# A change to a kernel

A Trainium2 kernel in raw Bass. Each change is traced through the code before it is run; then its result is given, and at the end why.

## The inputs

From the reference program:

~~~python
D_MODEL = 1024
BATCH = 1
SEQ = 128
DEPTH = 4
DEC_BATCH = 1
DEC_SEQ = 256
PAST_LEN = 128
GRID_W = 64
N_MIXERS = 4
Q_BLOCK = 128
RMS_EPS = 1e-6
ROPE_THETA = 10000.0
NEG_INF = -1e30
D_FF = 2816
FFN_RES = 0.5
N_MOD = 9
HEAD_DIM = 64
A_HEADS = 16
A_KV_HEADS = 4
A_WINDOW = 128
B_HEADS = 16
B_KV_HEADS = 4
C_HEADS = 16
C_Q_RANK = 384
C_KV_RANK = 256
C_NOPE = 64
C_ROPE = 32
C_V = 64
C_QK = C_NOPE + C_ROPE
D_HEADS = 16
NA_ROWS = 8
NA_COLS = 16
NA_QCOLS = 16
NA_KCOLS = 2 * NA_COLS
N_A = (DEPTH + 3) // 4
N_B = (DEPTH + 2) // 4
N_C = (DEPTH + 1) // 4
N_D = DEPTH // 4
kernel_name = 'hybrid_diffusion_interleaved_step'
~~~

The reference program's inputs, by name, type and shape:

~~~text
x_prompt: float32 [1, 128, 1024]
x_sample: float32 [1, 256, 1024]
cache_a_k: float32 [1, 1, 128, 4, 64]
cache_a_v: float32 [1, 1, 128, 4, 64]
cache_b_k: float32 [1, 1, 128, 4, 64]
cache_b_v: float32 [1, 1, 128, 4, 64]
cache_c_kv: float32 [1, 1, 128, 256]
cache_c_krope: float32 [1, 1, 128, 32]
cache_d_k: float32 [1, 1, 128, 16, 64]
cache_d_v: float32 [1, 1, 128, 16, 64]
c: float32 [1, 1024]
c_ctx: float32 [1024]
mod_w: float32 [4, 1024, 9216]
mod_b: float32 [4, 9216]
norm_ff1: float32 [4, 1024]
norm_mix: float32 [4, 1024]
norm_ff2: float32 [4, 1024]
ff1_w_gu: float32 [4, 1024, 5632]
ff1_w_down: float32 [4, 2816, 1024]
ff2_w_gu: float32 [4, 1024, 5632]
ff2_w_down: float32 [4, 2816, 1024]
a_w_qkv: float32 [1, 1024, 1536]
a_q_norm: float32 [1, 64]
a_k_norm: float32 [1, 64]
a_sink: float32 [1, 16]
a_w_o: float32 [1, 1024, 1024]
b_w_qkv: float32 [1, 1024, 1536]
b_q_norm: float32 [1, 64]
b_k_norm: float32 [1, 64]
b_w_o: float32 [1, 1024, 1024]
c_w_down: float32 [1, 1024, 672]
c_q_lnorm: float32 [1, 384]
c_kv_lnorm: float32 [1, 256]
c_w_uq: float32 [1, 384, 1536]
c_w_ukv: float32 [1, 256, 2048]
c_q_norm: float32 [1, 96]
c_k_norm: float32 [1, 96]
c_w_o: float32 [1, 1024, 1024]
d_w_qkv: float32 [1, 1024, 3072]
d_q_norm: float32 [1, 64]
d_k_norm: float32 [1, 64]
d_rpb: float32 [1, 16, 15, 31]
d_w_o: float32 [1, 1024, 1024]
~~~

## The kernel

This version passes the check below. Parts that the changes do not touch are left out, as marked.

~~~python
from contextlib import ExitStack
import numpy as np
import concourse.bass as bass
from concourse import mybir
ALU = mybir.AluOpType
ACT = mybir.ActivationFunctionType
AX = mybir.AxisListType
F32 = mybir.dt.float32
F32R = mybir.dt.float32r
P = 128
D = 1024
KD = D // P
N_CTX = 128
N_LAT = 256
N_TOK = N_CTX + N_LAT
TT = N_TOK // P
# ... lines 17 to 23 left out
HD = 64
# ... lines 25 to 29 left out
C_Q_RANK, C_KV_RANK, C_ROPE, C_NOPE = 384, 256, 32, 64
# ... lines 31 to 49 left out
C_BANKS = ((0, 1, 2), (3, 4, 5))
# ... lines 51 to 66 left out
B_S = (0, 2)
B_PT = (4, 5)
B_O = 6
B_P = 7
PAIRS = HEADS // 2
OWN_PAIRS = {"A": 8, "B": 8, "C": 4, "D": 8}
BATCHES = 2 * PAIRS
GROUPS = {"A": 4, "B": 4, "C": 8, "D": 8}
HPG = {"A": 4, "B": 4, "C": 2, "D": 2}
KVPG = {"A": 1, "B": 1, "C": 2, "D": 2}
# ... lines 77 to 80 left out
def chunk_base():
    per = {"F": GU_STEPS + DN_STEPS, "A": 4 + WO_STEPS, "B": 4 + WO_STEPS,
# ... lines 83 to 107 left out
def proj_bank(kind, g, t):
    if kind == "C" and g == 2:
        return (B_P, B_O)[t % 2]
    if t == 1 and (g == 2 or kind == "D" and g == 3):
        return B_O
    return (t, (B_PT[1], B_O, B_PT[0], B_P)[t] if kind == "C" else (B_P, B_O, B_WARM)[t % 3], B_P)[min(g, 2)]
def per_pair(kind):
    return HPG[kind] // 2
SPREAD = (((0, 0, 6, True),), ((0, 6, KD, False), (1, 0, 4, True)),
          ((1, 4, KD, False), (2, 0, 2, True)), ((2, 2, KD, True),))
def fills(kind, b):
    g, i = divmod(b, 2 * per_pair(kind))
    if b >= BATCHES or g + 2 >= GROUPS[kind]:
# ... lines 121 to 125 left out
def chunks_split(kind, b):
    g, i = divmod(b, 2 * per_pair(kind))
    if b >= BATCHES or i != (3 if per_pair(kind) == 2 else 0):
# ... lines 129 to 142 left out
class Count:
    def __init__(self, sem, start=0):
        self.sem, self.n, self.at = sem, start, {}
    def mark(self, key, times=1):
        self.at[key] = self.n
        self.n += times
    def after(self, key, i=0):
        return self.at[key] + i + 1
class Chain:
    def __init__(self, eng, s):
        self.eng, self.sem, self.base, self.per, self.i, self.local = eng, s, 0, 0, None, 0
# ... lines 154 to 156 left out
    def link(self, ins):
        ins.then_inc(self.sem, 1)
        self.local += 1
        self.eng.wait_ge(self.sem, self.value())
# ... lines 161 to 165 left out
def qkt_types(kind, p):
    if kind in "AB":
# ... lines 168 to 171 left out
def build(nc, a, out):
    with ExitStack() as ctx:
        def sb(name, shape, dt=F32):
            return ctx.enter_context(nc.sbuf_tensor(name, shape, dt))[:]
        def sem(name):
            return ctx.enter_context(nc.semaphore(name))
        ps = ctx.enter_context(nc.psum_tensor("ps", [P, 8, 512], F32))[:]
        x = sb("x", [P, KD, N_TOK])
        h_room = [sb(f"h_{what}", [P, KD * N_ROW + ROOM_LO], F32R) for what in ("hi", "lo")]
# ... lines 181 to 187 left out
        ident = sb("ident", [P, P])
        ones = sb("ones", [P, P])
# ... lines 190 to 215 left out
        boot_rows_ready = sem("boot_rows_ready")
        boot_turned = sem("boot_turned")
        mod_in = sem("mod_in")
        slab_used = sem("slab_used")
        act_ready = Count(sem("act_ready"), 2)
        x_updated = Count(sem("x_updated"), 2)
        sq_ready = Count(sem("sq_ready"))
        ssq_ready = Count(sem("ssq_ready"), 1)
        silu_ready = Count(sem("silu_ready"))
        act_hi_ready = Count(sem("act_hi_ready"))
        prod_ready = Count(sem("prod_ready"))
        a_ready = Count(sem("a_ready"))
        u_ready = Count(sem("u_ready"), 2)
        rbc_ready = Count(sem("rbc_ready"))
        shift_hi_ready = Count(sem("shift_hi_ready"))
        stats_made = Count(sem("stats_made"))
        ms_ready = Count(sem("ms_ready"))
        rstd_ready = Count(sem("rstd_ready"))
        rbc_made = Count(sem("rbc_made"))
        xr_ready = Count(sem("xr_ready"))
        h_hi_ready = Count(sem("h_hi_ready"))
        h_ready = Count(sem("h_ready"))
        proj_made = Count(sem("proj_made"))
# ... lines 239 to 244 stand in the diff
        qn_ready = Count(sem("qn_ready"))
        qkt_made = Count(sem("qkt_made"))
        qkt_ready = Count(sem("qkt_ready"))
        s_made = Count(sem("s_made"))
        max_ready = Count(sem("max_ready"))
        sink_shifted = Count(sem("sink_shifted"))
        exp_ready = Count(sem("exp_ready"))
        p_scaled = Count(sem("p_scaled"))
        pt_made = Count(sem("pt_made"))
        pt_ready = Count(sem("pt_ready"))
        o_made = Count(sem("o_made"))
        ot_hi_ready = Count(sem("ot_hi_ready"))
        ot_ready = Count(sem("ot_ready"))
        wo_half = Count(sem("wo_half"))
        c_raw_ready = sem("c_raw_ready")
        c_kv_made = sem("c_kv_made")
        c_q_made = sem("c_q_made")
        c_q_sq_ready = sem("c_q_sq_ready")
        c_q_ms_ready = Count(sem("c_q_ms_ready"))
        c_q_rs_ready = Count(sem("c_q_rs_ready"))
        c_rstd_ready = Count(sem("c_rstd_ready"))
        c_norm_ready = Count(sem("c_norm_ready"))
        c_t_made = sem("c_t_made")
# ... lines 268 to 277 left out
        sq_ready.mark(-1, KD)
        ssq_ready.mark(-1, KD)
        for s in range(N_STAGE):
            kind = stage_kind(s)
            n_chunks = CB[s + 1] - CB[s]
            w_split_hi.mark(s, n_chunks)
            w_split_lo.mark(s, n_chunks)
            w_used.mark(s, n_chunks)
            if kind == "F":
                for c in (act_ready, a_ready, u_ready, silu_ready, act_hi_ready, prod_ready):
                    c.mark(s, GU_STEPS)
                rbc_ready.mark(s)
                shift_hi_ready.mark(s)
            else:
                if kind == "C":
                    for key in ("q ms", "q", "kv ms", "kr", "kv"):
                        c_norm_ready.mark(key)
                    for c in (c_rstd_ready, c_q_ms_ready, c_q_rs_ready):
                        c.mark("q ms")
                    c_rstd_ready.mark("kv ms")
                    for g in range(GROUPS[kind]):
                        kr_scaled.mark((s, g))
                        c_rotated.mark((s, g))
                if kind in "AB":
                    gains_made.mark(s)
                for g in range(GROUPS[kind]):
                    proj_made.mark((s, g), proj_tiles(kind) - 1)
                    raw_ready.mark((s, g), proj_tiles(kind))
# ... lines 306 to 311 stand in the diff
                for p in range(PAIRS):
                    types = len(qkt_types(kind, p))
                    qkt_made.mark((s, p), types)
                    qkt_ready.mark((s, p), types)
                    for i in range(2):
                        for c in (s_made, max_ready, sink_shifted, exp_ready, p_scaled, o_made):
                            if c is not sink_shifted or kind == "A":
                                c.mark((s, p, i))
                        pt_made.mark((s, p, i), 2)
                        pt_ready.mark((s, p, i), 2)
                    ot_hi_ready.mark((s, p))
                    ot_ready.mark((s, p))
                wo_half.mark(s, WO_STEPS)
                for g in range(GROUPS[kind]):
                    n_kv += 32 if kind != "C" or g == 0 else 0
                    kv_sent[s, g] = n_kv
            kv_sent[s] = n_kv
            for c in (x_updated, sq_ready):
                c.mark(s, KD)
            ssq_ready.mark(s, KD if stage_kind(s + 1) == "F" else KD - 1)
            for c in (ms_ready, rstd_ready, rbc_made, stats_made):
                c.mark(s)
            for c in (xr_ready, h_hi_ready, h_ready):
                if kind != "F":
                    c.mark(s, 2 * KD)
                elif c is not xr_ready:
                    c.mark(s, KD)
        tiles = {}
        for kind in "FABCD":
            with ExitStack() as own:
                def part(name, shape, dt=F32):
                    return own.enter_context(nc.sbuf_tensor(f"{kind}_{name}", shape, dt))[:]
                v = tiles[kind] = {}
                if kind == "F":
# ... lines 346 to 348 left out
                    v["act"] = [part(f"act_{what}", [P, KF * N_TOK + 120], F32R) for what in ("hi", "lo")]
# ... lines 350 to 353 left out
                nh = HPG[kind] + KVPG[kind]
# ... lines 355 to 359 left out
                if kind == "C":
                    v["qraw"] = [part(f"qraw{i}", [P, TT, 2, C_QK]) for i in range(2)]
                    v["kraw"] = [part(f"kraw{i}", [P, 4, 2, C_NOPE]) for i in range(2)]
                    v["qn"] = part("qn", [P, 4, 4, C_QK])
# ... lines 364 to 399 left out
                else:
                    v["raw"] = [part(f"raw{i}", [P, TT, QKV_W]) for i in range(4)]
                    v["nrm"] = part("nrm", [P, TT, nh * HD])
                    v["qn"] = part("qn", [P, TT, (HPG[kind] + 2) * HD])
                    v["g"] = part("g", [P, nh * HD])
                    v["qt"] = rbc[:, 0:N_TOK].unsqueeze(1)
                    v["kt"] = part("kt", [P, 1, N_TOK])
                    v["ck"] = part("ck", [P, KV_HEADS if kind in "AB" else HEADS // 2, N_PAST])
                    v["cv"] = part("cv", [P, (KV_HEADS if kind in "AB" else HEADS) * HD])
# ... lines 409 to 411 left out
                    if kind in "AB":
                        v["rope"] = part("rope", [P, 2, nh * HD])
                        v["cos"] = part("cos", [P, 2, HD])
                        v["sin"] = part("sin", [P, 2, HD])
                        v["cg"] = part("cg", [P, 2, nh * HD])
                        v["sg"] = part("sg", [P, 2, nh * HD])
                    if kind == "A":
# ... lines 419 to 442 left out
        mixer_loads = {
            "A": ["g", "cos", "sin", "mask", "sink", "ck", "cv"],
# ... lines 445 to 449 left out
        for kind in "ABCD":
# ... lines 451 to 453 left out
        scale_of = {"A": HD ** -0.5, "B": HD ** -0.5, "C": C_QK ** -0.5, "D": HD ** -0.5}
        n_down = {"A": 0, "B": 0, "C": 2, "D": 0}
# ... lines 456 to 474 left out
        def _(sp):
            def load_w(n, par, dst_w, src):
                sp.wait_ge(w_split_lo.sem, n + par + 1)
                sp.dma_start(w_raw[par][:, 0:dst_w], src).then_inc(w_landed[par], 16)
# ... lines 479 to 489 left out
            sp.dma_start(ident[:], a["ident"]).then_inc(consts_in, 16)
# ... lines 491 to 499 left out
            for s in range(N_STAGE):
# ... lines 501 to 519 left out
                else:
                    for c in range(CB[s + 1] - CB[s]):
                        src, n = chunk_src(s, c)
                        load_w(CB[s] + c - c % 2, c % 2, n, src)
# ... lines 524 to 532 left out
        def _(pool):
            pool.memset(ones[:], 1.0).then_inc(pool_step, 1)
            pool.memset(neghalf[:], -0.5).then_inc(pool_step, 1)
            pool.wait_ge(pool_step, 2)
            def power(dst, src, ready, key, done):
                pool.wait_ge(ready.sem, ready.after(key))
                n = src.shape[1]
                pool.tensor_tensor(dst, src, neghalf[:, 0:n], ALU.pow).then_inc(done.sem, 1)
            for s in range(N_STAGE):
# ... lines 542 to 548 left out
                for name in mixer_loads[kind]:
                    dst = v[name][:, 3, :] if name == "kr" else v[name][:]
                    pool.dma_start(dst, a[f"{kind.lower()}_{name}"]).then_inc(mixer_in, 16)
                def load_bias(g):
                    if g >= 2:
                        pool.wait_ge(max_ready.sem, max_ready.after((s, g - 2, 1)))
                    for rl in range(2):
                        for h in range(2):
                            src = a["d_rpb"]
                            at = ((2 * g + h) * RPB_R + 5 - rl) * RPB_W
                            pool.dma_start(v["bias"][g % 2][GRID_W * rl:GRID_W * (rl + 1), h],
                                           bass.AP(tensor=src.tensor, offset=src.offset + at,
                                                   ap=[[1, GRID_W], [RPB_W, 6], [1, GRID_W]])
                                           ).then_inc(bias_in[g % 2], 16)
                def rotate(g):
                    raw = v["raw"][g % 4][:, 1:TT, 0:(HPG[kind] + KVPG[kind]) * HD]
# ... lines 565 to 567 left out
                    for e in range(2):
                        ins = pool.tensor_tensor(v["rope"].rearrange(pair, two=2)[:, :, :, e],
                                                 raw.rearrange(pair, two=2)[:, :, :, 1 - e],
                                                 v["sg"].rearrange(pair, two=2)[:, :, :, e], ALU.mult)
                    ins.then_inc(rope_ready.sem, 1)
# ... lines 573 to 575 left out
                if kind == "C":
                    for c, key in enumerate(("q ms", "kv ms")):
                        power(v["crs"][:, c, :], v["cms"][:, c, :], c_norm_ready, key, c_rstd_ready)
                    pool.wait_ge(c_norm_ready.sem, c_norm_ready.after("kv"))
                    pool.wait_ge(mixer_in, n_loads[kind])
                    for name, src in (("new_c_kv", v["cdn"][:, 0, C_Q_RANK:C_Q_RANK + C_KV_RANK]),
                                      ("new_c_krope", v["cdn"][:, 0, C_Q_RANK + C_KV_RANK:C_DOWN])):
                        pool.dma_start(out[name], src).then_inc(kv_out, 16)
                for g in range(GROUPS[kind]):
                    nh = {"A": 15, "B": 15, "C": 14, "D": 12}[kind]
                    at = 0
                    if kind == "C" and g == 0:
                        at = 2 * TT
                        power(v["hrs"][0][:, 0:at], v["hms"][:, 0:at], c_q_ms_ready, "q ms", c_q_rs_ready)
                    if kind in "AB":
                        rotate(g)
                    power(v["hrs"][g % len(v["hrs"])][:, at:nh], v["hms"][:, at:nh], hms_ready, (s, g), hrs_ready)
                    if kind == "C":
                        if g == 0:
                            pool.wait_ge(c_krr_ready, 1)
                        else:
                            pool.wait_ge(qkt_made.sem, qkt_made.after((s, g - 1), 3))
                        pool.wait_ge(hrs_ready.sem, hrs_ready.after((s, g)))
                        r = v["hrs"][g % 2][:, 2 * TT:nh].rearrange("p (t h) -> p t h", h=2).unsqueeze(3)
# ... lines 600 to 605 stand in the diff
                        kw = KVPG[kind] * HD
                        pool.wait_ge(qn_ready.sem, qn_ready.after((s, g)))
                        key = v["kout"][:] if kind == "D" else v["qn"][:, 0, HPG[kind] * HD:HPG[kind] * HD + kw]
                        pool.dma_start(out[f"new_{kind.lower()}_k"][:, g * kw:(g + 1) * kw], key).then_inc(kv_out, 16)
                        pool.dma_start(out[f"new_{kind.lower()}_v"][:, g * kw:(g + 1) * kw],
                                       v["raw"][g % 4][:, 0, QKV_W - kw:QKV_W]).then_inc(kv_out, 16)
            pool.wait_ge(kv_out, kv_sent[N_STAGE - 1])
        @block.tensor
        def _(pe):
            chain = Chain(pe, pe_step)
            pe.sem_inc(w_used.sem, 2)
            def stay_busy(n, bank):
# ... lines 618 to 623 stand in the diff
                    mm = pe.matmul(ps[:, B_NORM, t:t + 1], ssq[:, t * P:(t + 1) * P], ones[:, 0:1],
                                   start=True, stop=True)
                mm.then_inc(stats_made.sem, 1)
            def mixer_stats(s):
                pe.wait_ge(ssq_ready.sem, ssq_ready.after(s - 1, KD - 2))
                for t in range(TT):
                    pe.matmul(ps[:, t, 0:1], ssq[:, t * P:(t + 1) * P], ones[:, 0:1], start=True, stop=False)
                pe.matmul(ps[:, B_WARM, 0:2 * P].rearrange("p (b c) -> p b c", b=2), ones[:],
                          ident[:].unsqueeze(1).to_broadcast([P, 2, P]), start=True, stop=True)
                pe.wait_ge(sq_ready.sem, sq_ready.after(s - 1, KD - 1))
                for t in range(TT):
                    mm = pe.matmul(ps[:, t, 0:1], sq[1][:, t * P:(t + 1) * P], ones[:, 0:1], start=False, stop=True)
                mm.then_inc(stats_made.sem, 1)
            def broadcast(s):
                pe.wait_ge(rstd_ready.sem, rstd_ready.after(s))
                for t in range(TT):
                    mm = pe.transpose(ps[:, B_NORM, t * P:(t + 1) * P], rstd[:, t:t + 1].to_broadcast([P, P]), ident[:])
                mm.then_inc(rbc_made.sem, 1)
            def gu_first(s):
                h_hi, h_lo = input_of(s)
                pe.wait_ge(w_split_lo.sem, w_split_lo.after(s, 0))
                w = [q[0][:, 0:GU_CHUNK].rearrange("p (k u c) -> p k u c", k=KD, u=2) for q in (w_hi, w_lo)]
                for k in range(KD):
# ... lines 647 to 723 left out
                pe.wait_ge(w_split_hi.sem, w_split_hi.after(s, c))
                pe.wait_ge(w_split_lo.sem, w_split_lo.after(s, c))
                for k in range(KD):
                    for t in range(proj_tiles(kind)):
                        if t < 2:
                            pe.wait_ge(h_ready.sem, h_ready.after(s, 2 * k + t))
                        project(s, 0, t, (k,))
            def turn_qk(s, p, types):
                kind = stage_kind(s)
                v = tiles[kind]
                g = p // per_pair(kind)
                if kind != "C":
                    pe.wait_ge(qn_ready.sem, qn_ready.after((s, g)))
                elif "q" in types:
                    pe.wait_ge(c_rotated.sem, c_rotated.after((s, g)))
                    if p == 0:
                        pe.wait_ge(raw_ready.sem, raw_ready.after((s, 1), 2))
                else:
                    pe.wait_ge(qn_ready.sem, qn_ready.after((s, g)))
                    pe.wait_ge(kr_scaled.sem, kr_scaled.after((s, g)))
                if p >= 2:
                    pe.wait_ge(pt_ready.sem, pt_ready.after((s, p - 2, 1), 1))
                for i, (what, n, w) in enumerate(qkt_types(kind, p)):
# ... lines 747 to 752 stand in the diff
                        for t in range(4 if what == "k" else TT):
                            src = v["qn"][:, t, 2 + n, :] if what == "k" else v["qraw"][g % 2][:, t, n, :]
                            mm = pe.transpose(ps[0:w, bank, t * P:(t + 1) * P], src, ident[:])
                    else:
                        at = (p % per_pair(kind)) * P if what == "q" else HPG[kind] * HD
                        for t in range(TT):
                            mm = pe.transpose(ps[:, bank, t * P:(t + 1) * P], v["qn"][:, t, at:at + P], ident[:])
                    mm.then_inc(qkt_made.sem, 1)
            def scores(s, b):
                kind = stage_kind(s)
                v = tiles[kind]
                p, x = divmod(b, 2)
                g, at, lat = p // per_pair(kind), first_col(x), 1 + x
                if x == 0:
                    pe.wait_ge(qkt_ready.sem, qkt_ready.after((s, p), len(qkt_types(kind, p)) - 1))
                if b >= 2:
                    pe.wait_ge(exp_ready.sem, exp_ready.at[(s, p, x)] - 1)
                elif b == 1:
                    pe.wait_ge(raw_ready.sem, raw_ready.after((s, 1), proj_tiles(kind) - 1))
                def query(i, t):
                    rows = slice(0, C_QK) if kind == "C" else slice(HD * i, HD * i + HD)
                    return v["qt"][rows, i if kind == "C" else 0, t * P:(t + 1) * P]
                def key(i):
# ... lines 776 to 792 left out
            def turn_p(s, b):
                kind = stage_kind(s)
                p, x = divmod(b, 2)
                pe.wait_ge(p_scaled.sem, p_scaled.after((s, p, x)))
                for i in range(2):
                    if b >= 1:
                        pe.wait_ge(pt_ready.sem, pt_ready.at[(s, p, x)] + i - 1)
                    for n in range(4 - x):
                        mm = pe.transpose(ps[:, B_PT[i], n * P:(n + 1) * P],
                                          tiles[kind]["p"][b % 3][:, i, n * P:(n + 1) * P], ident[:])
                    mm.then_inc(pt_made.sem, 1)
            def values(s, b, tiles_of):
                kind = stage_kind(s)
                v = tiles[kind]
                p, x = divmod(b, 2)
                g, at, lat = p // per_pair(kind), first_col(x), 1 + x
                pe.wait_ge(pt_ready.sem, pt_ready.after((s, p, x), 1))
                if x == 0 and p >= 1:
                    pe.wait_ge(ot_ready.sem, ot_ready.after((s, p - 1)))
                def out(i, t):
                    return ps[HD * i:HD * i + HD, B_O, t * P:(t + 1) * P]
                def val(t, i):
# ... lines 815 to 821 left out
                    return v["raw"][g % 4][:, t, col:col + HD]
                def turned(i, col):
                    return v["pt"][2 * (b % 2) + i][:, col:col + P]
                if b == 0:
                    g_last, t_last = {"A": (2, 1), "B": (2, 1), "C": (2, 3), "D": (3, 1)}[kind]
# ... lines 827 to 884 left out
            def turn_latent(rows, what):
                pe.wait_ge(c_norm_ready.sem, c_norm_ready.after(what))
                for n in rows:
                    for t in range(TT):
                        mm = pe.transpose(ps[:, CT_BANKS[n], t * P:(t + 1) * P],
                                          tiles["C"]["cdn"][:, t, n * P:(n + 1) * P], ident[:])
# ... lines 891 to 910 left out
            def up(s, g, t, what):
                v = tiles["C"]
                par = (n_down["C"] + g) % 2
                lh, at, w, col, n = ((v["cqT_hi"], v["cqT_lo"]), 0, C_UQ_W, 0, KQ) if what == "q" else (
# ... lines 915 to 924 left out
            def boot_rows_of_modulation():
                pe.wait_ge(consts_in, 16)
                pe.wait_ge(cond_t_ready, 2)
                for c in range(2):
                    for k in range(KD):
                        mm = pe.transpose(ps[:, 2 * c + k // 4, (k % 4) * P:(k % 4 + 1) * P],
                                          cond_t[:, k, c:c + 1].to_broadcast([P, P]), ident[:])
# ... lines 932 to 941 left out
                rows = ident.rearrange("p (n c) -> p n c", n=4)[:, :, 0:2]
# ... lines 943 to 949 left out
            for s in range(N_STAGE):
# ... lines 951 to 971 left out
                n_g = GROUPS[kind]
                if kind == "C":
                    compress(s)
                    first_groups(s)
                else:
                    first_projection(s)
                    for t in range(TT - 1):
                        projection(s, 1, t)
                    projection(s, 1, TT - 1, 0, KD - 2)
                if kind == "C":
                    turn_qk(s, 0, "q")
                    turn_qk(s, 0, "k")
                else:
                    turn_qk(s, 0, "qk")
                if kind != "C":
                    projection(s, 1, TT - 1, KD - 2, KD)
                pe.wait_ge(mixer_in, n_loads[kind])
                for b in range(BATCHES + 3):
                    first, last = ahead(kind, b)
                    ahead_of_scores = fills(kind, b)[:1] if kind == "C" and b == 0 else []
                    for piece in ahead_of_scores:
                        projection(s, *piece)
                    if b < BATCHES:
# ... lines 995 to 1000 stand in the diff
                        if not piece[-1] and piece not in ahead_of_scores:
                            projection(s, *piece)
                    turn = b % 2 == 1 and b + 1 < BATCHES
                    if turn and kind == "C":
                        if b >= 3:
                            values(s, b - 3, "l")
                        turn_qk(s, (b + 1) // 2, "q")
                        if b >= 3:
                            values(s, b - 3, "c")
                        turn_qk(s, (b + 1) // 2, "k")
                    else:
                        if b >= 3:
                            values(s, b - 3, "cl")
                        if turn:
                            turn_qk(s, (b + 1) // 2, "qk")
                    for piece in fills(kind, b):
                        if piece[-1]:
                            projection(s, *piece)
                    for m, p in last:
                        output(s, m, p)
                begun = [[q for b in range(BATCHES + 3) for z in ahead(kind, b) for m, q in z if m == i] for i in range(KD)]
                for c in range(WO_STEPS):
                    n = n_down[kind] + n_g + c
# ... lines 1024 to 1035 left out
        def _(act):
            chain = Chain(act, act_step)
# ... lines 1038 to 1041 left out
            def split_hi_half(n, par, w, half):
# ... lines 1043 to 1045 left out
                ins = act.activation(w_hi[par][:, cols], w_raw[par][:, cols], ACT.Copy)
                if half == 1:
                    ins.then_inc(w_split_hi.sem, 1)
# ... lines 1049 to 1087 left out
            def raw(s, g, t):
# ... lines 1089 to 1098 left out
                if kind != "C":
                    act.activation(v["raw"][g % 4][:, t, :], bank[:, 0:QKV_W], ACT.Copy).then_inc(raw_ready.sem, 1)
# ... lines 1101 to 1106 left out
            def squares_of(s, g):
# ... lines 1108 to 1110 left out
                if kind != "C":
                    if g >= 1:
                        done = hms_ready if kind == "D" else qn_ready
                        act.wait_ge(done.sem, done.after((s, g - 1)))
                    nn = (HPG[kind] + KVPG[kind]) * HD
                    act.activation(v["nrm"][:], v["raw"][g % 4][:, :, 0:nn], ACT.Square).then_inc(rsq_ready.sem, 1)
# ... lines 1117 to 1123 left out
            def qk_copies(s, p):
                kind = stage_kind(s)
                v = tiles[kind]
                for i, (what, n, w) in enumerate(qkt_types(kind, p)):
                    act.wait_ge(qkt_made.sem, qkt_made.after((s, p), i))
                    dst = v["kt" if what == "k" else "qt"][0:w, n, :]
                    src = ps[0:w, B_PT[i % 2], 0:dst.shape[1]]
                    if kind in "AB":
                        act.activation(dst, src, ACT.Copy).then_inc(qkt_ready.sem, 1)
                    else:
                        j = 0 if what == "q" else 1
                        act.activation(dst, src, ACT.Copy, scale=v["gT"][0:w, j:j + 1]).then_inc(qkt_ready.sem, 1)
            def context_probabilities(s, b):
                kind = stage_kind(s)
                v = tiles[kind]
                p, x = divmod(b, 2)
# ... lines 1140 to 1146 left out
            def latent_probabilities(s, b):
                kind = stage_kind(s)
                p, x = divmod(b, 2)
# ... lines 1150 to 1152 left out
                for i in range(2):
                    j = n - 2 + i
                    ins = act.activation(pr[:, i, at:at + w], ps[:, B_S[b % 2] + i, at:at + w], ACT.Exp,
                                         bias=st[:, 1, j:j + 1], scale=query_scale(kind, p, i, 1 + x),
                                         accum_out=st[:, 2, j:j + 1])
                if kind == "A":
                    act.wait_ge(sink_shifted.sem, sink_shifted.after((s, p, x)))
                    ins = act.activation(st[:, 3, 0:n], st[:, 3, 0:n], ACT.Exp)
                ins.then_inc(exp_ready.sem, 1)
            def p_copy(s, b):
                kind = stage_kind(s)
                p, x = divmod(b, 2)
# ... lines 1165 to 1167 left out
                for i in range(2):
                    act.wait_ge(pt_made.sem, pt_made.after((s, p, x), i))
                    act.activation(tiles[kind]["pt"][2 * (b % 2) + i][:, 0:w], ps[:, B_PT[i], 0:w],
                                   ACT.Copy).then_inc(pt_ready.sem, 1)
            def o_hi(s, p):
                act.wait_ge(o_made.sem, o_made.after((s, p, 1)))
                act.activation(turned_out(stage_kind(s), p)[0], ps[:, B_O, 0:N_TOK],
                               ACT.Copy).then_inc(ot_hi_ready.sem, 1)
            def compress(s):
                v = tiles["C"]
                def down(c, t):
                    w, at = C_DOWN_COLS[c], C_Q_RANK * c
                    src, n = ps[:, C_BANKS[c][t], :], (C_Q_RANK, C_KV_RANK)[c]
                    act.activation(v["cdn"][:, t, at:at + w], src[:, 0:w], ACT.Copy)
                    chain.link(act.activation(v["junk"][:, 0:n], src[:, 0:n], ACT.Square,
# ... lines 1183 to 1203 left out
                for t in range(TT):
                    act.wait_ge(c_q_made, t + 1)
                    raw_queries(0, t)
                    ins = act.activation(v["sq0"][:, t].rearrange("p h d -> p (h d)"),
                                         ps[:, proj_bank("C", 0, t), 0:C_UQ_W], ACT.Square)
                ins.then_inc(c_q_sq_ready, 1)
# ... lines 1210 to 1233 left out
            for s in range(N_STAGE):
# ... lines 1235 to 1261 left out
                for t in range(last + 1):
                    raw(s, 0, t)
                squares_of(s, 0)
                split_chunk(nd + 2)
                for t in range(last + 1):
                    if t == last and kind != "C":
                        qk_copies(s, 0)
                    raw(s, 1, t)
# ... lines 1270 to 1272 left out
                for b in range(BATCHES + 3):
                    done = [[(g, t) for g, t, k0, k1, at_end in fills(kind, b) if k1 == KD and at_end == late]
                            for late in (False, True)]
                    if 2 <= b < BATCHES + 2 and not (per_pair(kind) == 1 and b == BATCHES - 3):
# ... lines 1277 to 1282 left out
                    if kind in "AB":
                        for g, t in done[0]:
                            raw(s, g, t)
                    raw_first = kind == "C" and b < 2
                    if raw_first:
                        for g, t in done[0]:
                            raw(s, g, t)
                    copies = b % 2 == 1 and b + 1 < BATCHES
                    copies_first = kind in "AB" or not fills(kind, b) or (kind in "CD" and b == 1)
                    if copies and copies_first:
                        qk_copies(s, (b + 1) // 2)
                    if b < BATCHES:
                        context_probabilities(s, b)
                        if kind in "CD" and b % 2 == 0 and not raw_first:
                            for g, t in done[0]:
                                raw(s, g, t)
                        if per_pair(kind) == 1 and b == BATCHES - 4:
                            p_copy(s, b - 1)
                        latent_probabilities(s, b)
                        if kind in "CD" and b % 2 == 1 and not raw_first:
                            for g, t in done[0]:
                                raw(s, g, t)
# ... lines 1305 to 1311 left out
                    for g, t in done[1]:
                        raw(s, g, t)
                    half = b - (BATCHES - 3 if per_pair(kind) == 2 else BATCHES - 2)
# ... lines 1315 to 1317 left out
                    g, i = divmod(b, 2 * per_pair(kind))
# ... lines 1319 to 1326 left out
        def _(dve):
            chain = Chain(dve, dve_step)
# ... lines 1329 to 1335 left out
            def bias_and_scale():
                dve.wait_ge(mod_in, 32)
                b = mod_b.rearrange("p (q t m) -> p q t m", t=3, m=KD)
                chain.link(dve.scalar_tensor_tensor(out=b[:, :, 1, :], in0=b[:, :, 1, :], scalar=1.0, in1=gains[:],
                                                    op0=ALU.add, op1=ALU.mult))
                b3 = mod_b.rearrange("p (l q t m) -> p l q t m", q=3, t=3, m=KD)
                for q in (0, 2):
                    chain.link(dve.tensor_scalar(b3[:, :, q, 2, :], b3[:, :, q, 2, :], FFN_RES, None, ALU.mult))
# ... lines 1344 to 1360 left out
            def boot_modulation():
                dve.wait_ge(boot_turned, 1)
                got = ps[:, B_BOOT[1], 0:32].rearrange("p (q n c) -> p n q c", q=4, n=4)
                for t in range(BOOT_PARTS):
                    def by_row(z):
                        return z.rearrange("p (n q) -> p n q", n=2).unsqueeze(3).to_broadcast([P, 2, 4, 2])
                    z = mod[:, t * KD:(t + 1) * KD, :].rearrange("p (n q) c -> p n q c", n=2)
                    src = got[:, 2 * t:2 * t + 2]
                    if t == 1:
                        chain.link(dve.tensor_tensor(z, src, by_row(gains[:, 0, :]), ALU.mult))
                        src = z
                    ins = dve.tensor_tensor(z, src, by_row(mod_b[:, t * KD:(t + 1) * KD]), ALU.add)
                ins.then_inc(slab_used, 2 * BOOT_PARTS * KD)
            def mod_ready(s, t):
                dve.wait_ge(slab_used, used(KD * (3 * s + t + 1) - 1))
            def inverse_rms(s):
# ... lines 1377 to 1380 left out
                chain.link(dve.memset(ssq[:], 0.0))
            def next_lo(s, m):
# ... lines 1383 to 1389 left out
                for c, (i, j) in enumerate(((0, P), (P, N_TOK))):
                    ins = dve.scalar_tensor_tensor(out=h_lo[:, m, i:j], in0=x[:, m, i:j], scalar=mm[:, KD + m, c:c + 1],
                                                   in1=h_hi[:, m, i:j], op0=ALU.mult, op1=ALU.subtract)
                ins.then_inc(h_ready.sem, 1)
# ... lines 1394 to 1425 left out
            def residual(s, m, bank, done, val):
                dve.wait_ge(done, val)
                g = mod[:, 3 * KD * (s % 3):3 * KD * (s % 3 + 1), :]
                for c, (i, j) in enumerate(((0, P), (P, N_TOK))):
                    xs, gate = x[:, m, i:j], g[:, 2 * KD + m, c:c + 1]
                    ins = dve.scalar_tensor_tensor(out=xs, in0=ps[:, bank, i:j], scalar=gate, in1=xs,
                                                   op0=ALU.mult, op1=ALU.add)
                ins.then_inc(x_updated.sem, 1)
            def gu_step(s, j, par, w_next):
# ... lines 1435 to 1440 left out
                for c, (a0, a1) in enumerate(((0, P), (P, N_TOK))):
                    ins = dve.scalar_tensor_tensor(out=tmp[par][:, a0:a1], in0=tmp[par][:, a0:a1],
                                                   scalar=tmp[par][:, N_TOK + c:N_TOK + c + 1],
                                                   in1=sq[par][:, a0:a1], op0=ALU.add, op1=ALU.mult)
                ins.then_inc(prod_ready.sem, 1)
# ... lines 1446 to 1467 left out
            def mixer_constants(s):
# ... lines 1469 to 1471 left out
                if kind == "C":
                    chain.link(dve.tensor_scalar(v["gT"][:, 0:1], v["gT"][:, 0:1], scale_of["C"], None, ALU.mult))
                    tail = v["g"][:, 0, C_NOPE:C_QK]
                    chain.link(dve.tensor_tensor(v["cg"][:], v["cos"][:], tail.unsqueeze(1).to_broadcast([P, 2, C_ROPE]),
# ... lines 1476 to 1478 left out
                    for e in range(2):
                        other = g2[:, :, 1 - e].unsqueeze(1).to_broadcast([P, 2, C_ROPE // 2])
                        chain.link(dve.tensor_tensor(sg[:, :, :, e], sin[:, :, :, e], other, ALU.mult))
                if kind in "AB":
                    nh = HPG[kind] + KVPG[kind]
                    g4 = v["g"].rearrange("p (h e two) -> p h e two", h=nh, two=2)
                    for t in range(2):
                        cos = v["cos"][:, t, :].unsqueeze(1).to_broadcast([P, nh, HD])
                        chain.link(dve.tensor_tensor(v["cg"][:, t, :].rearrange("p (h d) -> p h d", h=nh),
                                                     v["g"].rearrange("p (h d) -> p h d", h=nh), cos, ALU.mult))
                        for e in range(2):
                            sg = v["sg"][:, t, :].rearrange("p (h e two) -> p h e two", h=nh, two=2)[:, :, :, e]
                            sin = v["sin"][:, t, :].rearrange("p (e two) -> p e two", two=2)[:, :, e]
                            chain.link(dve.tensor_tensor(sg, g4[:, :, :, 1 - e],
                                                         sin.unsqueeze(1).to_broadcast([P, nh, HD // 2]), ALU.mult))
                    dve.sem_inc(gains_made.sem, 1)
                if kind == "A":
                    chain.link(dve.tensor_scalar(v["nsink"][:], v["sink"][:], -1.0, None, ALU.mult))
            def head_sums(s, g):
# ... lines 1498 to 1500 left out
                if kind == "C":
                    for z, n, at in ((v["sqq"], 6, 0), (v["sqk"], 8, 6))[1 if g == 0 else 0:]:
                        chain.link(dve.tensor_reduce(v["hms"][:, at:at + n].rearrange("p (t h) -> p t h", h=2), z,
                                                     AX.X, ALU.add))
                    k = v["hms"][:, 6:14].rearrange("p (t h) -> p t h", h=2)
                    chain.link(dve.tensor_tensor(k, k, v["krsq"][:].unsqueeze(2).to_broadcast([P, 4, 2]), ALU.add))
                    first, n, width = 6 if g == 0 else 0, 14, C_QK
                else:
                    first = 0
                    nh = HPG[kind] + KVPG[kind]
                    n, width = TT * nh, HD
                    chain.link(dve.tensor_reduce(v["hms"][:, 0:n].rearrange("p (t h) -> p t h", h=nh),
                                                 v["nrm"].rearrange("p t (h d) -> p t h d", h=nh), AX.X, ALU.add))
                hms = v["hms"][:, first:n]
                dve.tensor_scalar(hms, hms, 1.0 / width, RMS_EPS, ALU.mult, ALU.add).then_inc(hms_ready.sem, 1)
            def rotate_heads(s, g):
                kind = stage_kind(s)
                v = tiles[kind]
                if kind == "D":
                    return
                if kind == "C":
                    ctx = v["qraw"][g % 2][:, 0, :, C_NOPE:C_QK]
                    lat = v["qraw"][g % 2][:, 1:TT, :, C_NOPE:C_QK]
                    gain = v["g"][:, 0, C_NOPE:C_QK].unsqueeze(1).to_broadcast([P, 2, C_ROPE])
                    chain.link(dve.tensor_tensor(ctx, ctx, gain, ALU.mult))
                    pair = "p t h (e two) -> p t h e two"
                    sg = v["sg"].rearrange("p t (e two) -> p t e two", two=2)
                    for e in range(2):
                        by = sg[:, :, :, e].unsqueeze(2).to_broadcast([P, 2, 2, C_ROPE // 2])
                        chain.link(dve.tensor_tensor(v["rope"].rearrange(pair, two=2)[:, :, :, :, e],
                                                     lat.rearrange(pair, two=2)[:, :, :, :, 1 - e], by, ALU.mult))
                    chain.link(dve.tensor_tensor(lat, lat, v["cg"][:].unsqueeze(2).to_broadcast([P, 2, 2, C_ROPE]),
                                                 ALU.mult))
                    chain.link(dve.tensor_tensor(lat, lat, v["rope"][:], ALU.add))
                    dve.sem_inc(c_rotated.sem, 1)
# ... lines 1536 to 1542 stand in the diff
            def scale_heads(s, g):
                kind = stage_kind(s)
                v = tiles[kind]
                qn = v["qn"]
                dve.wait_ge(hrs_ready.sem, hrs_ready.after((s, g)))
                if g >= 1:
                    p = g * per_pair(kind) - 1
                    dve.wait_ge(qkt_made.sem, qkt_made.after((s, p), len(qkt_types(kind, p)) - 1))
                if kind == "C":
                    r = v["hrs"][g % 2][:, 2 * TT:2 * TT + 8].rearrange("p (t h) -> p t h", h=2).unsqueeze(3)
                    dve.tensor_tensor(qn[:, :, 2:4, 0:C_NOPE], v["kraw"][g % 2][:], r.to_broadcast([P, 4, 2, C_NOPE]),
                                      ALU.mult).then_inc(qn_ready.sem, 1)
                    return
# ... lines 1556 to 1566 stand in the diff
                else:
                    dve.tensor_copy(qn[:, :, nh * HD:(nh + 1) * HD], qn[:, :, (nh - 1) * HD:nh * HD]
                                    ).then_inc(qn_ready.sem, 1)
            def rotary_key():
                v = tiles["C"]
                kr, krr, r = v["kr"], v["krr"], v["rope"].rearrange("p t h d -> p (t h) d")
                chain.link(dve.tensor_tensor(krr[:], kr[:], kr[:], ALU.mult))
                chain.link(dve.tensor_reduce(v["krsq"][:], krr[:], AX.X, ALU.add))
                gain = v["g"][:, 1, C_NOPE:C_QK].unsqueeze(1).to_broadcast([P, 4, C_ROPE])
                chain.link(dve.tensor_tensor(krr[:], kr[:], gain, ALU.mult))
                pair = "p t (e two) -> p t e two"
                for e in range(2):
                    chain.link(dve.tensor_tensor(r[:, 0:2].rearrange(pair, two=2)[:, :, :, e],
                                                 krr[:, 1:TT].rearrange(pair, two=2)[:, :, :, 1 - e],
                                                 v["sin"].rearrange(pair, two=2)[:, :, :, e], ALU.mult))
                chain.link(dve.tensor_tensor(krr[:, 1:TT], krr[:, 1:TT], v["cos"][:], ALU.mult))
                chain.link(dve.tensor_tensor(krr[:, 1:TT], krr[:, 1:TT], r[:, 0:2], ALU.add))
            def head_bias(s, g):
                v = tiles["D"]
                dve.wait_ge(bias_in[g % 2], 64 * (g // 2 + 1))
                b = v["bias"][g % 2].rearrange("p h d c -> p (h d) c")
                chain.link(dve.scalar_tensor_tensor(out=b, in0=b, scalar=1 / scale_of["D"],
                                                    in1=v["mask"][:].unsqueeze(1).to_broadcast([P, 12, GRID_W]),
                                                    op0=ALU.mult, op1=ALU.add))
            def maximum(s, b):
                kind = stage_kind(s)
                v = tiles[kind]
                p, x = divmod(b, 2)
# ... lines 1595 to 1597 left out
                if kind == "A":
                    blk = both[:, :, at + (1 - x) * P:at + (2 - x) * P]
                    chain.link(dve.tensor_tensor(blk, blk, v["mask"][:, x, :].unsqueeze(1).to_broadcast([P, 2, P]),
                                                 ALU.add))
                if kind == "D":
# ... lines 1603 to 1607 left out
                    chain.link(dve.tensor_tensor(blk, blk, rev, ALU.add))
                parts = ([(0, P)] if x == 0 else []) + [(at, N_LAT + N_PAST)]
                for j, (col, w) in enumerate(parts):
                    chain.link(dve.tensor_reduce(st[:, 0, 2 * j:2 * j + 2], both[:, :, col:col + w], AX.X, ALU.max))
# ... lines 1612 to 1619 left out
                if kind != "A":
                    dve.tensor_scalar(nb, mx, -scale_of[kind], None, ALU.mult).then_inc(max_ready.sem, 1)
                    return
                def of_heads(t):
                    return t[:, 2 * p:2 * p + 2].unsqueeze(1).to_broadcast([P, n // 2, 2])
# ... lines 1625 to 1630 left out
            def inverse(s, b):
                kind = stage_kind(s)
                v = tiles[kind]
                p, x = divmod(b, 2)
# ... lines 1635 to 1637 left out
                if kind == "A":
                    chain.link(dve.tensor_tensor(st[:, 2, 0:n], st[:, 2, 0:n], st[:, 3, 0:n], ALU.add))
                r = st[:, 4, 0:n]
                chain.link(dve.reciprocal(r, st[:, 2, 0:n]))
                parts = ([(0, P)] if x == 0 else []) + [(at, N_LAT + N_PAST)]
                for j, (col, w) in enumerate(parts):
                    part = pr[:, :, col:col + w]
                    ins = dve.tensor_tensor(part, part, r[:, 2 * j:2 * j + 2].unsqueeze(2).to_broadcast([P, 2, w]),
                                            ALU.mult)
                ins.then_inc(p_scaled.sem, 1)
            def o_lo(s, p):
                hi, lo = turned_out(stage_kind(s), p)
                dve.wait_ge(ot_hi_ready.sem, ot_hi_ready.after((s, p)))
                dve.tensor_tensor(lo, ps[:, B_O, 0:N_TOK], hi, ALU.subtract).then_inc(ot_ready.sem, 1)
            def compress(s):
# ... lines 1653 to 1657 left out
                def normed(c, i, j, key):
                    dve.wait_ge(c_rstd_ready.sem, c_rstd_ready.after(key))
                    for t in range(TT):
                        ins = dve.scalar_tensor_tensor(out=v["cdn"][:, t, i:j], in0=v["cdn"][:, t, i:j],
                                                       scalar=v["crs"][:, c, t:t + 1], in1=v["gd"][:, i:j],
                                                       op0=ALU.mult, op1=ALU.mult)
                    ins.then_inc(c_norm_ready.sem, 1)
# ... lines 1665 to 1683 left out
                chain.link(dve.tensor_reduce(hms.rearrange("p (t h) -> p t h", h=2), v["sq0"], AX.X, ALU.add))
# ... lines 1685 to 1692 left out
            chain.link(dve.memset(ssq[:], 0.0))
            chain.link(dve.memset(rbc[:, N_TOK:N_MOVE], 1.0))
# ... lines 1695 to 1701 left out
            for s in range(N_STAGE):
# ... lines 1703 to 1737 left out
                for b in range(BATCHES + 3):
                    g, i = divmod(b, 2 * per)
                    norm_next = g + 1 < n_g
                    early = kind in "CD" and b % 2 == 0
                    if early and 1 <= b < BATCHES + 1:
# ... lines 1743 to 1749 left out
                    if b < BATCHES:
# ... lines 1751 to 1756 left out
                    if not early and 1 <= b < BATCHES + 1:
# ... lines 1758 to 1771 left out
                    if b == BATCHES:
# ... lines 1773 to 1784 left out
def kernel(**inputs):
# ... lines 1786 to 1801 left out
    a["ident"] = np.eye(P, dtype=np.float32)
# ... lines 1803 to 1808 left out
    def qkv(w, heads, kv_heads, groups):
        w = w.reshape(KD, P, -1)
        nq, nk = heads * HD, kv_heads * HD
# ... lines 1812 to 1825 left out
    for kind in "ab":
# ... lines 1827 to 1845 left out
    a["c_gT"] = np.ones((P, 2), np.float32)
# ... lines 1847 to 1869 left out
    arrays, ins = {}, {}
    for name, v in a.items():
        v = np.ascontiguousarray(v)
        arrays[f"in_{name}"] = v
        ins[name] = nc.dram_tensor(f"in_{name}", v.shape, F32, kind="ExternalInput").ap()
    outputs = {name: nc.dram_tensor(f"out_{name}", shape, F32, kind="ExternalOutput").ap()
               for name, shape in outs.items()}
    build(nc, ins, outputs)
# ... lines 1878 to 1885 left out
~~~

## The check

Each version is built for the chip and then run in the instruction-level simulator with its race detector on. The run must end, and the outputs must be finite and agree with the reference within bounds. A version can fail by a data race, a semaphore race, a deadlock, NaN or inf, wrong values, a read of memory that it has not written, or a refusal by the build. The simulator fills memory that was never written with NaN and refuses most reads of bytes that still belong to an earlier tile.

## Change 1, to the kernel above

~~~diff
--- before.py
+++ after.py
@@ -239,6 +239,8 @@
         raw_ready = Count(sem("raw_ready"))
         rsq_ready = Count(sem("rsq_ready"))
         rope_ready = Count(sem("rope_ready"))
+        ctx_ready = Count(sem("ctx_ready"))
+        keys_twice = Count(sem("keys_twice"))
         gains_made = Count(sem("gains_made"))
         hms_ready = Count(sem("hms_ready"))
         hrs_ready = Count(sem("hrs_ready"))
@@ -306,6 +308,9 @@
                     rsq_ready.mark((s, g))
                     if kind in "AB":
                         rope_ready.mark((s, g))
+                        if g:
+                            ctx_ready.mark((s, g))
+                            keys_twice.mark((s, g))
                     hms_ready.mark((s, g))
                     hrs_ready.mark((s, g))
                     qn_ready.mark((s, g))
@@ -600,6 +605,13 @@
                         pool.tensor_tensor(v["qn"][:, :, 2:4, C_NOPE:C_QK],
                                            v["krr"][:].unsqueeze(2).to_broadcast([P, 4, 2, C_ROPE]),
                                            r.to_broadcast([P, 4, 2, C_ROPE]), ALU.mult).then_inc(kr_scaled.sem, 1)
+                    if kind in "AB" and g:
+                        heads = HPG[kind] * HD
+                        pool.tensor_tensor(v["nrm"][:, 0, :], v["raw"][g % 4][:, 0, 0:heads + HD], v["g"][:],
+                                           ALU.mult).then_inc(ctx_ready.sem, 1)
+                        pool.wait_ge(qn_ready.sem, qn_ready.after((s, g)))
+                        pool.tensor_copy(v["qn"][:, :, heads + HD:heads + 2 * HD],
+                                         v["qn"][:, :, heads:heads + HD]).then_inc(keys_twice.sem, 1)
                     if kind == "D" and 1 <= g and g + 1 < GROUPS[kind]:
                         load_bias(g + 1)
                     if kind != "C":
@@ -618,6 +630,9 @@
                 for _ in range(n):
                     pe.matmul(ps[:, bank, :].rearrange("p (b c) -> p b c", b=4), ones[:],
                               ident[:].unsqueeze(1).to_broadcast([P, 4, P]), start=True, stop=True)
+            def hold_clock(n):
+                for _ in range(n):
+                    pe.matmul(ps[:, B_O, N_TOK:N_TOK + P], ones[:], ident[:], start=True, stop=True)
             def stats(s):
                 pe.wait_ge(ssq_ready.sem, ssq_ready.after(s - 1, KD - 1))
                 for t in range(TT):
@@ -747,6 +762,8 @@
                     if what not in types:
                         continue
                     bank = B_PT[i % 2]
+                    if kind in "AB" and g and what == "k":
+                        pe.wait_ge(keys_twice.sem, keys_twice.after((s, g)))
                     if i >= 2:
                         pe.wait_ge(qkt_ready.sem, qkt_ready.after((s, p), i - 2))
                     if kind == "C":
@@ -995,6 +1012,8 @@
                         scores(s, b)
                     for m, p in first:
                         output(s, m, p)
+                    if kind == "A" and b == BATCHES - 5:
+                        hold_clock(7)
                     if 2 <= b < BATCHES + 2:
                         turn_p(s, b - 2)
                     for piece in fills(kind, b):
@@ -1536,7 +1555,8 @@
                     return
                 nn = (HPG[kind] + KVPG[kind]) * HD
                 raw, z = v["raw"][g % 4][:, :, 0:nn], v["nrm"]
-                dve.tensor_tensor(z[:, 0, :], raw[:, 0, :], v["g"][:], ALU.mult)
+                if g == 0:
+                    dve.tensor_tensor(z[:, 0, :], raw[:, 0, :], v["g"][:], ALU.mult)
                 chain.link(dve.tensor_tensor(z[:, 1:TT], raw[:, 1:TT], v["cg"][:], ALU.mult))
                 dve.wait_ge(rope_ready.sem, rope_ready.after((s, g)))
                 chain.link(dve.tensor_tensor(z[:, 1:TT], z[:, 1:TT], v["rope"][:], ALU.add))
@@ -1556,11 +1576,18 @@
                 if g >= 1:
                     dve.wait_ge(kv_out, kv_sent[s, g - 1])
                 nh = HPG[kind] + KVPG[kind]
+                if kind in "AB" and g:
+                    dve.wait_ge(ctx_ready.sem, ctx_ready.after((s, g)))
+                    dve.wait_ge(keys_twice.sem, keys_twice.at[s, g])
                 src = v["raw"][g % 4][:, :, 0:nh * HD] if kind == "D" else v["nrm"][:]
                 r = v["hrs"][0][:, 0:TT * nh].rearrange("p (t h) -> p t h", h=nh).unsqueeze(3)
-                chain.link(dve.tensor_tensor(qn[:, :, 0:nh * HD].rearrange("p t (h d) -> p t h d", h=nh),
-                                             src.rearrange("p t (h d) -> p t h d", h=nh),
-                                             r.to_broadcast([P, TT, nh, HD]), ALU.mult))
+                ins = dve.tensor_tensor(qn[:, :, 0:nh * HD].rearrange("p t (h d) -> p t h d", h=nh),
+                                        src.rearrange("p t (h d) -> p t h d", h=nh),
+                                        r.to_broadcast([P, TT, nh, HD]), ALU.mult)
+                if kind in "AB" and g:
+                    ins.then_inc(qn_ready.sem, 1)
+                    return
+                chain.link(ins)
                 if kind == "D":
                     cols = slice(HPG[kind] * HD, nh * HD)
                     dve.tensor_tensor(v["kout"][:], qn[:, 0, cols], v["g"][:, cols], ALU.mult).then_inc(qn_ready.sem, 1)
~~~

### Trace

1. Hunks in order.
- Two new Counts, `ctx_ready` and `keys_twice`, start at 0.
- Both are marked once per (s, g) for kinds A and B when g is 1, 2 or 3.
- Pool gains, for A/B and g >= 1, a multiply into `nrm[:, 0, :]`, then a wait on `qn_ready`, then a copy of `qn` columns 256:320 to 320:384.
- PE gains `hold_clock(n)`, which writes bank `B_O` = 6, columns 384:512.
- `turn_qk` gains a `keys_twice` wait before "k".
- The PE batch loop calls `hold_clock(7)` at b = 11 in kind A.
- DVE `rotate_heads` does the context multiply only for g = 0.
- DVE `scale_heads` waits on both new semaphores, then for g >= 1 puts the `qn_ready` increment on the scaling multiply and returns.

2. Counts. For the first A stage, `keys_twice.at[s, 1]` = 0, `at[s, 2]` = 1, `at[s, 3]` = 2, and `after` gives 1, 2, 3. Pool increments once for each of g = 1, 2, 3, as it does for `ctx_ready`. A later A/B stage continues from 3. Pool alone raises both, in its program order, and `qn_ready` still gets one DVE increment per group. No other engine can fill these counts.

3. Shapes and operands. HPG = 4 and KVPG = 1, so `heads` = 256 and nh = 5. `nrm[:, 0, :]` is 320 wide, `raw[...][:, 0, 0:320]` is 320, and `g` is 320. `qn` is (4+2)*64 = 384 wide, so the copy 256:320 to 320:384 fits and matches the old DVE copy `nh * HD:(nh + 1) * HD`. All operands are in SBUF, which GpSimd may access. No new buffer is made.

4. Can Pool overwrite squares still being summed? `power(... hms_ready, (s, g), ...)` waits for the `hms_ready` of this group before the multiply. On DVE, the `tensor_reduce` over `nrm` is in `chain.link`, whose wait precedes the `tensor_scalar` that raises `hms_ready`. So both the ACT square's write and the reduce's read are finished. DVE's rotation touches `z[:, 1:TT]`, which is disjoint from row 0.

5. Sources of the Pool multiply. `raw[g % 4]` was read by the square that `rsq_ready` reports, and Pool's own `rotate(g)` reads the same tile earlier; its waits are in lines left out. `g` is read by DVE to build `sg`, before `gains_made`. `rotate` reads `sg` on Pool, but the printed lines do not show the wait it uses. The `hms_ready` wait also puts Pool behind DVE work; DVE's call of `mixer_constants` is in omitted lines. Only four groups exist, so `raw[g % 4]` is not reused inside the stage.

6. Does DVE consume row 0 too early? For g = 1, `dve.wait_ge(ctx_ready.sem, ctx_ready.after((s, g)))` asks for 1, raised when Pool's multiply completes. The scaling multiply reads all of `nrm` after that. For g = 3 it asks for 3. Rows 1 and 2 are covered by the existing `chain.link`.

7. Next writer of `nrm`. ACT `squares_of(s, g + 1)` waits `qn_ready` of g. That increment now comes from the scaling multiply itself, the last reader of `nrm`, so the earlier signal is sufficient. `hrs[0]` is rewritten only after the next `hms_ready`, which follows `rsq_ready`, the ACT square and that same `qn_ready`. Dropping the DVE self-wait exposes neither tile.

8. `qn` hazards.
- RAW on Pool: the copy waits `qn_ready` of g, so it sees DVE's columns 256:320.
- RAW on PE: the "k" transpose reads 256:384 and waits `keys_twice` after (s, g). The "q" transposes read 0:256, complete at `qn_ready`.
- WAR for group 2: DVE overwrites 256:320 only after `keys_twice` reaches 1, so group 1's copy has read them.
- WAR for columns 320:384: Pool's copy in g follows `qn_ready` of g, which follows DVE's wait on `qkt_made` for the last pair of g-1. PE has then read the old doubled key.
- The output DMA of g-1 is covered by `kv_out, kv_sent[s, g - 1]`.
- For g = 1, the doubled key of group 0 is still DVE's copy, and its `qn_ready` comes from that copy.

9. Cycle? Pool at g needs `hms_ready`, produced by `head_sums`. That must precede `rotate_heads`, which destroys the squares. Pool then gives `hrs_ready` and `ctx_ready`, and only afterwards waits `qn_ready`. DVE's scale needs those two, PE's earlier pair and Pool's earlier copy. PE's "k" needs Pool's copy, which needs only DVE. For g = 3 the order is the same, so no loop closes. Pool already waited `qn_ready` before its output DMAs, so the block moves only slightly earlier.

10. `hold_clock(7)`. At b = 11, PE has run `scores(11)` and any `first` outputs. The previous `values` call was batch 7 at b = 10, finishing pair 3 in bank 6. Is an accumulation group open there? For A, `values(s, b - 3, "cl")` does both parts in one call, and batch 8 starts pair 4 later. `start=True` clears bits over the whole bank on its quadrants, but clears no data, and pair 3's sums are finished. Columns 384:512 lie outside `0:N_TOK`, so values survive.

11. Are bank 6's readers ordered with it? `o_hi` reads `ps[:, B_O, 0:N_TOK]` after `o_made`, then `o_lo` reads it and raises `ot_ready`. PE's printed wait, `ot_ready.after((s, p - 1))`, is in `values` for batch 8, after `hold_clock`. `scores(11)` waits only `exp_ready.at[(s, 5, 1)] - 1`, meaning the exponentials of batch 9, and that does not imply `o_hi` of pair 3. The Trainium skill's PSUM page says a TensorE write and a ScalarE or VectorE read collide in one bank and quadrant even at disjoint columns. The printed lines therefore leave a possible bank conflict.

12. One thing can close it. The `first` list from `ahead(kind, b)` runs `output(s, m, p)` just before `hold_clock`. Pair 3 is finished by `values` at b = 10, so an output of pair 3 is the natural entry at b = 11, and it would have to wait for `ot_ready` of pair 3. The bodies of `ahead` and `output` are left out, so this stays open. Partial outputs kept open between batches would also explain the use of spare columns of bank 6 instead of bank 7.

13. Operands of `hold_clock`: `ones` and `ident` are [128, 128] fp32, the output is 128 columns inside one bank, and PE writes stay in program order with `values(8)`. This is legal.

14. Weighing. The Pool handoff closes everywhere with explicit waits. The riskiest new access is the write to bank 6 at b = 11 beside `o_hi` and `o_lo` of pair 3. Its bytes are disjoint, and its bank ordering depends on an unseen output wait. The forecast leans to a pass; if it fails, a bank conflict comes first.

Verdict before the run: it passes the check (chance of passing: 66 in 100).

### Result

The version failed with a data race.

~~~text
PsumBankConflict: PSUM bank conflict (core 0): Activation READ(ps) and the earlier PE WRITE(ps) both use PSUM bank 6, partitions 0-31, and nothing orders them: the earlier instruction is PE instruction #2180 and engine Activation is only synchronized with PE instructions through #2170.
Prior Instruction I-2726 :  PE Matmult out=[dt.float32@ps_set+3456:[[4096, 128], [1, 128]]] in=[dt.float32@ident_set:[[128, 128], [1, 128]], dt.float32@ones_set:[[128, 128], [1, 128]]] start_tensor_calc=True stop_tensor_calc=True tile_size=(128, 128) tile_position=(0, 0) 
Current Instruction I-11024 : ACT Activation wait:S[o_made]>=8 out=[dt.float32r@A_oT_hi_set+1152:[[3072, 128], [1, 384]]] in=[dt.float32@ps_set+3072:[[4096, 128], [1, 384]], 0, 1, 0] func=ActivationFunctionType.Copy  update:S[ot_hi_ready]++1
~~~

## Trying a fix

Step 11 found it: PE #2180 is in `hold_clock(7)` at b = 11, and the Activation is pair 3's `o_hi`, ordered only through #2170 by `o_made` >= 8. The write must follow `ot_ready` of pair 3; b = 12 does, and avoids a new wait ahead of `turn_p`.

~~~diff
--- before.py
+++ after.py
@@ -1013,5 +1013,5 @@
                     for m, p in first:
                         output(s, m, p)
-                    if kind == "A" and b == BATCHES - 5:
+                    if kind == "A" and b == BATCHES - 4:
                         hold_clock(7)
                     if 2 <= b < BATCHES + 2:
~~~

At b = 12, PE has passed the `ot_ready` wait of pair 3 in `values` for batch 8. Pair 4's `o_hi` needs `o_made` of batch 9, raised later in PE order. No semaphore count or space changes. Batch 8 results stay in bank 6, but columns 384:512 spare their data; the remaining risk is an accumulation group left open there by an unprinted line, or a later fault in the Pool handoff. Chance of passing: 81 in 100.

The patched version passed the check.

The run confirms the order at b = 12 in the simulator; the patched version was not run on a chip. The patch cures the fault and gives up the filler's place between `scores(11)` and `turn_p(9)`. "The write must follow `ot_ready` of pair 3" is too strong: another free bank would do. In bank 6 itself the same place at b = 10 is also ordered by the printed lines, though no run tried it: it follows the `ot_ready` wait of pair 2 in `values` of batch 6, and pair 3's `o_hi` waits for `o_made` of batch 7, which PE raises after it. Right after `values` of batch 8, at b = 11, is another place. No run tested the Pool handoff alone.

## Why change 1 failed

The rule is that of the PSUM page of the Trainium skill: two engines in one bank and quadrant need an order, even at disjoint columns. Before the change, the next printed PE write to bank 6 after pair 3 stood behind the `ot_ready` wait in `values` of batch 8. On a chip, overlapping accesses could raise `PSUM_COLLISION` and return wrong data to the read.

The trace in hindsight. Step 12 went wrong. It said "an output of pair 3 is the natural entry at b = 11, and it would have to wait for `ot_ready` of pair 3". Neither the entry nor the wait was printed. Step 14 let this possibility outweigh the printed order that step 11 had traced.

The message shows that no wait ahead of that matmul covered the read.

The printed code pointed to a failure, although the bodies of `ahead` and `output` are left out: `hold_clock(7)` has no wait of its own, the printed lines of `scores(11)` do not wait for pair 3's readers, and the loop puts `values(s, b - 3, "cl")` after the filler.

Step 12's remark that partial outputs would explain the choice of bank 6 was also a guess. The Pool handoff steps agree with the printed waits, and the patched version passed with that handoff unchanged. Step 14's "closes everywhere with explicit waits" still said more than the printed lines show, since step 5 left some waits to lines left out.

To carry over. When filler matmuls are added to a PSUM bank, order them against every ScalarE or VectorE access to the same bank and quadrant: either PE waits for the access before the filler, or the access waits for the filler or a later matmul. Unused columns give no protection, and a PE wait that stands after the filler does not hold the filler back.
